# A change to a kernel

A Trainium2 kernel in Tile for eight cores. Each change is traced through the code before it is run; then its result is given, and at the end why.

## The inputs

From the reference program:

~~~python
D_MODEL = 2048
BATCH = 1
SEQ = 256
DEPTH = 2
N_MIXERS = 2
N_HEADS = 16
HEAD_DIM = D_MODEL // N_HEADS
ATTN_WIDTH = N_HEADS * HEAD_DIM
MOBA_BLOCK = 256
MOBA_TOPK = 3
Q_CHUNK = 8
ROPE_THETA = 10000.0
CONV_WIDTH = D_MODEL
CONV_K = 31
RMS_EPS = 1e-6
LN_EPS = 1e-5
NEG = -1e30
N_ATTN_LAYERS = (DEPTH + 1) // 2
N_CONV_LAYERS = DEPTH // 2
kernel_name = "hybrid_moba_conformer_sandwich"
_drawn_inputs = setup_float32
def setup_float32(seed: int = 0) -> dict:
    key = jax.random.key(0)
    ks = jax.random.split(key, 16)
    f32 = jnp.float32
    nrm = lambda k, shape, scale: jax.random.normal(k, shape, f32) * scale
    return {
        "x": nrm(ks[0], (BATCH, SEQ, D_MODEL), 1.0),
        "pre_norm_g": 1.0 + nrm(ks[1], (DEPTH, D_MODEL), 0.05),
        "post_norm_g": 1.0 + nrm(ks[2], (DEPTH, D_MODEL), 0.05),
        "attn_w_in": nrm(ks[3], (N_ATTN_LAYERS, D_MODEL, 4 * ATTN_WIDTH), D_MODEL ** -0.5),
        "attn_w_out": nrm(ks[4], (N_ATTN_LAYERS, ATTN_WIDTH, D_MODEL), ATTN_WIDTH ** -0.5),
        "conv_w_in": nrm(ks[5], (N_CONV_LAYERS, D_MODEL, 3 * CONV_WIDTH), D_MODEL ** -0.5),
        "conv_b_in": nrm(ks[6], (N_CONV_LAYERS, 2 * CONV_WIDTH), 0.02),
        "conv_w_dw": nrm(ks[7], (N_CONV_LAYERS, CONV_K, CONV_WIDTH), CONV_K ** -0.5),
        "conv_b_dw": nrm(ks[8], (N_CONV_LAYERS, CONV_WIDTH), 0.02),
        "conv_ln_g": 1.0 + nrm(ks[9], (N_CONV_LAYERS, CONV_WIDTH), 0.05),
        "conv_ln_b": nrm(ks[10], (N_CONV_LAYERS, CONV_WIDTH), 0.02),
        "conv_w_out": nrm(ks[11], (N_CONV_LAYERS, CONV_WIDTH, D_MODEL), CONV_WIDTH ** -0.5),
        "conv_b_out": nrm(ks[12], (N_CONV_LAYERS, D_MODEL), 0.02),
    }
def setup_float32(seed=0):
    import zlib
    import numpy as np
    out = dict(_drawn_inputs(seed))
    spreads = {}
    factors = {'conv_b_in': 4.332, 'conv_ln_b': 4.847}
    for name, (base, spread) in spreads.items():
        noise = np.random.default_rng([zlib.crc32(name.encode()), seed]).standard_normal(out[name].shape)
        drawn = base * np.exp(spread * noise) if base else spread * noise
        out[name] = __import__('jax').numpy.asarray(drawn.astype(out[name].dtype))
    for name, factor in factors.items():
        out[name] = (out[name] * factor).astype(out[name].dtype)
    return out
def setup_inputs():
    return {k: jnp.asarray(v).astype(jnp.bfloat16) for k, v in setup_float32(0).items()}
~~~

## The kernel

This version passes the check below. Lines that stand in the diff are not repeated here, as marked.

~~~python
import math
import ml_dtypes
import numpy as np
import concourse.bass as bass
from concourse import mybir
BF = mybir.dt.bfloat16
F32 = mybir.dt.float32
ACTF = mybir.ActivationFunctionType
ALU = mybir.AluOpType
AX = mybir.AxisListType
# ... lines 11 to 17 stand in the diff
def _tables():
    p = np.arange(128)
    ident = np.eye(128)
    mask = np.where(p[None, :] > p[:, None], -1e30, 0.0)
    perm = np.zeros((128, 128))
    perm[(p + 64) % 128, p] = 1.0
    m32 = 0.5 * (p[:, None] % 32 == np.arange(32)[None, :])
    e0 = np.zeros((128, 32))
    e0[0, :] = 1.0
    inv = 1.0 / (10000.0 ** (np.arange(64) * 2.0 / 128.0))
    ang = np.arange(256)[None, :] * inv[:, None]
    cos = np.concatenate([np.cos(ang), np.cos(ang)], 0)
    sin = np.concatenate([-np.sin(ang), np.sin(ang)], 0)
    b = np.concatenate([ident, mask, perm, m32, e0, cos, sin], 1).astype(ml_dtypes.bfloat16)
    g128 = (p[:, None] % 32 == p[None, :] % 32).astype(np.float32)
    f = np.concatenate([ident, g128, np.ones((128, 128))], 1).astype(np.float32)
    return b, f
def kernel(tc, ins, outs):
    nc = tc.nc
    G = [list(range(8))]
    tb, tf = _tables()
    tabb = nc.inline_tensor(tb, name="tabb")
    tabf = nc.inline_tensor(tf, name="tabf")
    out = outs[0]
    x = ins["x"]
    w0 = ins["attn_w_in"][0].rearrange("(k p) n -> p k n", p=128)
    wo0 = ins["attn_w_out"][0].rearrange("(k p) n -> p k n", p=128)
    w1 = ins["conv_w_in"][0].rearrange("(k p) n -> p k n", p=128)
    wo1 = ins["conv_w_out"][0].rearrange("(k p) n -> p k n", p=128)
# ... lines 47 to 77 stand in the diff
        m32 = cb[:, 384:416]
        e0 = cb[:, 416:448]
        cosT = cb[:, 448:704]
# ... lines 81 to 131 stand in the diff
        nc.vector.memset(eps6[:], 1e-6)
        eps5 = T([128, 1], "eps5", F32)
        nc.vector.memset(eps5[:], 1e-5)
        U = [T([128, 4, 284], f"U{m}") for m in range(2)]
        for m in range(2):
# ... lines 137 to 157 stand in the diff
            for c in range(4):
                tp = P([128, 4, 256], f"t{c % 2}", "tp", BF)
                for k in range(4):
                    for t in range(2):
# ... lines 162 to 176 stand in the diff
                tmp = T(shape, nm, F32)
                nc.scalar.activation(tmp[:], src, ACTF.Ln, bias=eps[0:shape[0], :], scale=1.0 / n)
                nc.scalar.activation(dst, tmp[:], ACTF.Exp, scale=-0.5)
            r0 = T([128, 2], "r0", F32)
            rsqrt(r0[:], ss[:], 2048, eps6, [128, 2], "lnr0")
            r0w = T([128, 2, 128], "r0w", F32)
            nc.vector.tensor_copy(r0w[:], r0[:].unsqueeze(2).broadcast_to([128, 2, 128]))
            r0p = P([128, 256], "m0", "r0p")
            for t in range(2):
                nc.tensor.matmul(r0p[:, t * 128:(t + 1) * 128], r0w[:, t, :], identf, start=True, stop=True)
            r0b = T([128, 256], "r0b", F32)
            nc.vector.tensor_copy(r0b[:], r0p[:])
            pq = [P([128, 2, 256], "a0", "pq"), P([128, 2, 256], "a1", "pk")]
            for k in range(16):
                for i in range(2):
                    for h in range(2):
# ... lines 193 to 210 stand in the diff
                raw = T([128, 2, 256], f"qraw{i}")
                nc.vector.tensor_tensor(raw[:], pq[i][:], bc2(r0b[:]), ALU.mult)
                sw = P([128, 2, 256], f"m{i}", "sw")
                nc.tensor.matmul(
                    sw[:].rearrange("p a b -> p (a b)"), perm, raw[:].rearrange("p a b -> p (a b)"),
                    start=True, stop=True)
                ra = T([128, 2, 256], f"ra{i}")
                nc.vector.tensor_tensor(ra[:], raw[:], bc2(cosT), ALU.mult)
                rb = T([128, 2, 256], f"rb{i}")
                nc.vector.tensor_tensor(rb[:], sw[:], bc2(sinT), ALU.mult)
                rr = T([128, 2, 256], f"rr{i}")
                nc.vector.tensor_tensor(rr[:], ra[:], rb[:], ALU.add)
                qk.append(rr)
            qr, kr = qk
            Pt = []
            for qt in range(2):
                n = 128 * (qt + 1)
                S = P([128, 2, n], f"t{qt}", f"S{qt}")
                for h in range(2):
                    nc.tensor.matmul(
                        S[:, h, :], qr[:, h, qt * 128:(qt + 1) * 128], kr[:, h, 0:n],
                        start=(h == 0), stop=False, skip_group_check=True)
                    nc.tensor.matmul(
                        S[:, h, qt * 128:(qt + 1) * 128], ident, maskU,
                        start=False, stop=True, skip_group_check=True)
                mx = T([128, 2], f"mx{qt}", F32)
                nc.vector.tensor_reduce(mx[:], S[:], AX.X, ALU.max)
                nm = T([128, 2], f"nm{qt}", F32)
                nc.vector.tensor_scalar(nm[:], mx[:], -scale, None, ALU.mult)
                pe_ = T([128, 2, n], f"pe{qt}")
                sm = T([128, 2], f"sm{qt}", F32)
                for h in range(2):
                    nc.scalar.activation(
                        pe_[:, h, :], S[:, h, :], ACTF.Exp, bias=nm[:, h:h + 1], scale=scale,
                        accum_out=sm[:, h:h + 1])
                rs = T([128, 2], f"rs{qt}", F32)
                nc.vector.reciprocal(rs[:], sm[:])
                pn = T([128, 2, n], f"pn{qt}")
# ... lines 249 to 385 stand in the diff
                    for j in range(4):
                        nc.tensor.matmul(
                            pcv[32 * j:32 * j + 32, :], Wc[:, (c * 4 + j) * 8 + q, :],
# ... lines 389 to 461 stand in the diff
                out=out[0, :, 512 * j:512 * j + 512].rearrange("(r t) c -> t r c", r=8),
                in_=fin[32 * j:32 * j + 32, :, :])
~~~

## The check

Each version is built for the chip and then run in the instruction-level simulator with its race detector on. The run must end, and the outputs must be finite and agree with the reference within bounds. A version can fail by a data race, a semaphore race, a deadlock, NaN or inf, wrong values, a read of memory that it has not written, or a refusal by the build. The simulator fills memory that was never written with NaN and refuses most reads of bytes that still belong to an earlier tile. Tile gives a tile its slot at its first write; tiles of one tag take their slots in the order in which the code first writes them, while other ready work may be reordered; a deadlock over slots is found when the kernel is built.

## Change 1, to the kernel above

~~~diff
--- before.py
+++ after.py
@@ -11,7 +11,7 @@
 ALLC = ("core_a", "core_b", "hbm")
 def input_shard_spec():
     return {
-        "attn_w_out": (None, None, ALLC),
+        "attn_w_out": (None, ALLC, None),
         "conv_w_dw": (None, None, ALLC),
         "conv_b_dw": (None, ALLC),
     }
@@ -47,31 +47,30 @@
     scale = 128.0 ** -0.5
     pid = nc.sync.partition_id()
     pida = nc.scalar.partition_id()
-    pidv = nc.vector.partition_id()
+    pidp = nc.gpsimd.partition_id()
     with tc.sbuf_pool(name="sb", bufs=1) as sb, tc.psum_pool(name="ps", bufs=1) as pp:
         def T(shape, name, dt=BF, tag=None):
             return sb.tile(shape, dt, name=name, tag=tag or name)
         def P(shape, tag, name, dt=F32):
             return pp.tile(shape, dt, name=name, tag=tag)
-        xin = T([128, 2, 2048], "xin", tag="xin")
+        xin = T([128, 2, 2048], "xin")
+        xo = T([32, 2048], "xo")
         cb = T([128, 960], "cb")
         cf = T([128, 384], "cf", F32)
-        vs = T([72, 128], "vs")
+        vs = T([84, 128], "vs")
         W0 = T([128, 16, 4, 256], "W0")
-        WO0 = T([128, 16, 256], "WO0")
+        WO0 = T([128, 2, 2048], "WO0")
         W1 = T([128, 16, 3, 256], "W1")
         WO1b = T([128, 8, 2048], "WO1b")
         gfin = T([128, 512], "gfin")
-        Adw = T([64, 128], "Adw")
-        oz0 = T([128, 8, 256], "oz0")
-        oz1 = T([128, 8, 256], "oz1")
-        yr = T([128, 2, 8, 256], "yr")
-        yr0 = yr[:, 0, :, :]
-        yr1 = yr[:, 1, :, :]
-        fin = yr[:].rearrange("p a b c -> p (a b c)").rearrange("p (r f) -> p r f", r=8)
-        st8 = T([8, 256], "st8", F32)
-        s2all = T([1, 8, 32], "s2all", F32)
-        RX = T([128, 8, 4, 32], "RX")
+        Aq = T([8, 4, 256], "Aq")
+        RYf = T([128, 4, 8, 128], "RYf")
+        RY = [RYf[:, i, :, :] for i in range(4)]
+        fin = RYf[:].rearrange("p a b c -> p (a b c)").rearrange("p (r f) -> p r f", r=8)
+        XA = [T([128, 8, 256], f"XA{i}") for i in range(2)]
+        r2all = T([128, 8, 32], "r2all", F32)
+        RU = T([128, 8, 64], "RU")
+        RZ = T([128, 8, 64], "RZ")
         ident = cb[:, 0:128]
         maskU = cb[:, 128:256]
         perm = cb[:, 256:384]
@@ -81,51 +80,51 @@
         sinT = cb[:, 704:960]
         identf = cf[:, 0:128]
         g128 = cf[:, 128:256]
-        onesf = cf[:, 256:384]
         xv = x[0].rearrange("(t p) c -> p t c", p=128)
-        for c in range(4):
+        kp = lambda ap: ap.rearrange("(k p) -> k p", p=128)
+        def ldx(c):
             nc.sync.dma_start(out=xin[:, :, c * 512:(c + 1) * 512], in_=xv[:, :, c * 512:(c + 1) * 512])
+        def ldw0(i, c, n):
+            nc.sync.dma_start(
+                out=W0[:, n * c:n * c + n, i, :], in_=w0[:, n * c:n * c + n, bass.ds(pid * 256 + 2048 * i, 256)])
         nc.scalar.dma_start(out=cb[:], in_=tabb[:, :])
-        kp = lambda ap: ap.rearrange("(k p) -> k p", p=128)
-        nc.scalar.dma_start(out=vs[0:32, :], in_=ins["pre_norm_g"][:, :].rearrange("l (k p) -> (l k) p", p=128))
-        for c in range(4):
-            nc.sync.dma_start(
-                out=W0[:, 4 * c:4 * c + 4, 0, :], in_=w0[:, 4 * c:4 * c + 4, bass.ds(pid * 256, 256)])
-            nc.sync.dma_start(
-                out=W0[:, 4 * c:4 * c + 4, 1, :], in_=w0[:, 4 * c:4 * c + 4, bass.ds(pid * 256 + 2048, 256)])
+        nc.gpsimd.dma_start(out=vs[0:32, :], in_=ins["pre_norm_g"][:, :].rearrange("l (k p) -> (l k) p", p=128))
+        ldx(0)
+        ldx(1)
+        ldw0(0, 0, 4)
+        ldw0(1, 0, 4)
+        ldx(2)
+        ldx(3)
+        for c in range(1, 4):
+            ldw0(0, c, 4)
+            ldw0(1, c, 4)
+        nc.gpsimd.dma_start(out=vs[32:48, :], in_=kp(ins["conv_ln_g"][0]))
+        nc.gpsimd.dma_start(out=vs[48:64, :], in_=kp(ins["conv_ln_b"][0]))
+        nc.gpsimd.dma_start(out=vs[64:80, :], in_=kp(ins["post_norm_g"][0]))
+        nc.gpsimd.dma_start(out=vs[80:82, :], in_=kp(ins["conv_b_dw"][0]))
+        vs2 = T([4, 128], "vs2")
+        for i in range(2):
+            nc.gpsimd.dma_start(
+                out=vs2[2 * i:2 * i + 2, :], in_=kp(ins["conv_b_in"][0])[bass.ds(pidp * 2 + 16 * i, 2), :])
         nc.scalar.dma_start(out=cf[:], in_=tabf[:, :])
-        nc.scalar.dma_start(out=vs[32:48, :], in_=kp(ins["conv_ln_g"][0]))
-        nc.scalar.dma_start(out=vs[48:64, :], in_=kp(ins["conv_ln_b"][0]))
-        nc.scalar.dma_start(out=vs[64:66, :], in_=kp(ins["post_norm_g"][0])[bass.ds(pida * 2, 2), :])
-        nc.scalar.dma_start(out=vs[66:68, :], in_=kp(ins["conv_b_in"][0])[bass.ds(pida * 2, 2), :])
-        nc.scalar.dma_start(out=vs[68:70, :], in_=kp(ins["conv_b_in"][0])[bass.ds(pida * 2 + 16, 2), :])
-        nc.scalar.dma_start(out=vs[70:72, :], in_=kp(ins["conv_b_dw"][0]))
-        for i in (2, 3):
+        nc.scalar.dma_start(out=xo[:], in_=x[0, bass.ds(pida * 32, 32), :])
+        nc.gpsimd.memset(Aq[:], 0.0)
+        wd = ins["conv_w_dw"][0]
+        nc.gpsimd.dma_start(out=Aq[0:7, :, :], in_=wd[0:28, :].rearrange("(q s) c -> q s c", s=4))
+        nc.gpsimd.dma_start(out=Aq[7:8, 0:3, :], in_=wd[28:31, :].unsqueeze(0))
+        for i in (3, 2):
             for c in range(2):
-                nc.sync.dma_start(
-                    out=W0[:, 8 * c:8 * c + 8, i, :],
-                    in_=w0[:, 8 * c:8 * c + 8, bass.ds(pid * 256 + 2048 * i, 256)])
+                ldw0(i, c, 8)
         nc.sync.dma_start(out=WO0[:], in_=wo0)
         for c in range(4):
             for i in range(3):
                 nc.sync.dma_start(
                     out=W1[:, 4 * c:4 * c + 4, i, :],
                     in_=w1[:, 4 * c:4 * c + 4, bass.ds(pid * 256 + 2048 * i, 256)])
-        nc.gpsimd.memset(Adw[:], 0.0)
-        wd = ins["conv_w_dw"][0]
-        for j in range(8):
-            nc.gpsimd.dma_start(
-                out=Adw[8 * j:8 * j + 7, :].rearrange("q (s c) -> q s c", s=4),
-                in_=wd[0:28, 32 * j:32 * j + 32].rearrange("(q s) c -> q s c", s=4))
-            nc.gpsimd.dma_start(
-                out=Adw[8 * j + 7:8 * j + 8, 0:96].rearrange("q (s c) -> q s c", s=3),
-                in_=wd[28:31, 32 * j:32 * j + 32].unsqueeze(0))
         for j in range(4):
             nc.gpsimd.dma_start(
                 out=gfin[32 * j:32 * j + 32, :],
                 in_=ins["post_norm_g"][1:2, 512 * j:512 * j + 512].broadcast_to([32, 512]))
-        for c in range(4):
-            nc.sync.dma_start(out=WO1b[:, 2 * c:2 * c + 2, :], in_=wo1[:, 8 + 2 * c:10 + 2 * c, :])
         onesb = T([128, 128], "onesb")
         nc.vector.memset(onesb[:], 1.0)
         eps6 = T([128, 1], "eps6", F32)
@@ -137,21 +136,23 @@
             nc.gpsimd.memset(U[m][:], 0.0)
         with tc.collective(
             replica_groups=G,
-            shared_outs=[oz0[:], oz1[:], yr[:], st8[:], s2all[:], RX[:].rearrange("p r a b -> p r (a b)")],
-            sems=8,
+            shared_outs=[t[:] for t in [RYf] + XA + [r2all, RU, RZ]],
+            sems=10,
         ) as cc:
-            def ag(k, dst, src, pat="R p f -> S p R f", acq=None):
-                inc = cc.remote_dma_broadcast_einops(dst, src, remote_sem=cc.sems[k], repeat=pat)
-                cc.wait_inc(cc.sems[k], inc, acquire=[acq if acq is not None else dst])
-            vps = P([128, 72], "m1", "vps", BF)
-            nc.tensor.transpose(vps[:], vs[:], ident[0:72, 0:72])
-            vT = T([128, 72], "vT", F32)
-            nc.vector.tensor_copy(vT[:], vps[:])
-            g0 = lambda k: vT[:, k:k + 1]
-            g1 = lambda k: vT[:, 16 + k:17 + k]
-            bgh = T([128, 2], "bgh", F32)
-            nc.vector.tensor_scalar(bgh[:], vT[:, 68:70], 0.5, None, ALU.mult)
-            xT = T([128, 16, 256], "xT")
+            nsem = iter(range(10))
+            def ag(dst, src, pat="R p f -> S p R f"):
+                sem = cc.sems[next(nsem)]
+                inc = cc.remote_dma_broadcast_einops(dst, src, remote_sem=sem, repeat=pat)
+                cc.wait_inc(sem, inc, acquire=[dst])
+            def a2a(dst, src):
+                sem = cc.sems[next(nsem)]
+                inc = cc.remote_dma_broadcast_einops(dst, src, remote_sem=sem, rearrange="R p S f -> S p R f")
+                cc.wait_inc(sem, inc, acquire=[dst])
+            g0p = P([128, 32], "m1", "g0p", BF)
+            nc.tensor.transpose(g0p[:], vs[0:32, :], ident[0:32, 0:32])
+            gT = T([128, 32], "gT", F32)
+            nc.vector.tensor_copy(gT[:], g0p[:])
+            g1 = lambda k: gT[:, 16 + k:17 + k]
             xg = T([128, 16, 256], "xg")
             ss8 = T([128, 8], "ss8", F32)
             junk = T([128, 512], "junk")
@@ -162,15 +163,22 @@
                         nc.tensor.transpose(
                             tp[:, k, t * 128:(t + 1) * 128],
                             xin[:, t, (4 * c + k) * 128:(4 * c + k + 1) * 128], ident)
-                nc.scalar.copy(xT[:, 4 * c:4 * c + 4, :], tp[:])
-                for k in range(4):
-                    nc.vector.tensor_scalar(
-                        xg[:, 4 * c + k, :], xT[:, 4 * c + k, :], g0(4 * c + k), None, ALU.mult)
+                nc.vector.tensor_tensor(
+                    xg[:, 4 * c:4 * c + 3, :], tp[:, 0:3, :],
+                    gT[:, 4 * c:4 * c + 3].unsqueeze(2).broadcast_to([128, 3, 256]), ALU.mult)
+                nc.scalar.activation(
+                    xg[:, 4 * c + 3, :], tp[:, 3, :], ACTF.Copy, scale=gT[:, 4 * c + 3:4 * c + 4])
             for c in range(4):
                 for t in range(2):
-                    nc.vector.scalar_tensor_tensor(
-                        junk[:], xin[:, t, c * 512:(c + 1) * 512], 1.0, xin[:, t, c * 512:(c + 1) * 512],
-                        ALU.mult, ALU.mult, accum_out=ss8[:, t * 4 + c:t * 4 + c + 1])
+                    if c < 2:
+                        nc.vector.scalar_tensor_tensor(
+                            junk[:], xin[:, t, c * 512:(c + 1) * 512], 1.0, xin[:, t, c * 512:(c + 1) * 512],
+                            ALU.mult, ALU.mult, accum_out=ss8[:, t * 4 + c:t * 4 + c + 1])
+                    else:
+                        junk2 = T([128, 512], "junk2")
+                        nc.scalar.activation(
+                            junk2[:], xin[:, t, c * 512:(c + 1) * 512], ACTF.Square,
+                            accum_out=ss8[:, t * 4 + c:t * 4 + c + 1])
             ss = T([128, 2], "ss", F32)
             nc.vector.tensor_reduce(ss[:], ss8[:].rearrange("p (t c) -> p t c", t=2), AX.X, ALU.add)
             def rsqrt(dst, src, n, eps, shape, nm):
@@ -193,18 +201,6 @@
                         nc.tensor.matmul(
                             pq[i][:, h, :], W0[:, k, i, h * 128:(h + 1) * 128], xg[:, k, :],
                             start=(k == 0 and h == 0), stop=(k == 15), skip_group_check=True)
-            pv = P([128, 2, 256], "a2", "pv")
-            for k in range(16):
-                for t in range(2):
-                    nc.tensor.matmul(
-                        pv[:, t, :], xg[:, k, t * 128:(t + 1) * 128], W0[:, k, 2, :],
-                        start=(k == 0 and t == 0), stop=(k == 15), skip_group_check=True)
-            pz = P([128, 2, 256], "a3", "pz")
-            for k in range(16):
-                for h in range(2):
-                    nc.tensor.matmul(
-                        pz[:, h, :], W0[:, k, 3, h * 128:(h + 1) * 128], xg[:, k, :],
-                        start=(k == 0 and h == 0), stop=(k == 15), skip_group_check=True)
             bc2 = lambda ap: ap.unsqueeze(1).broadcast_to([128, 2, 256])
             qk = []
             for i in range(2):
@@ -249,137 +245,186 @@
                 for h in range(2):
                     nc.vector.tensor_scalar(pn[:, h, :], pe_[:, h, :], rs[:, h:h + 1], None, ALU.mult)
                 Pt.append(pn)
-            vv = T([128, 2, 256], "vv")
-            for t in range(2):
-                nc.scalar.activation(vv[:, t, :], pv[:, t, :], ACTF.Copy, scale=r0[:, t:t + 1])
+            pts = []
+            for h in range(2):
+                ptp = P([128, 3, 128], f"m{h}", "ptp", BF)
+                nc.tensor.transpose(ptp[:, 0, :], Pt[0][:, h, :], ident)
+                nc.tensor.transpose(ptp[:, 1, :], Pt[1][:, h, 0:128], ident)
+                nc.tensor.transpose(ptp[:, 2, :], Pt[1][:, h, 128:256], ident)
+                pt_ = T([128, 3, 128], f"pts{h}")
+                nc.vector.tensor_copy(pt_[:], ptp[:])
+                pts.append(pt_)
+            pz = P([128, 2, 256], "a3", "pz")
+            for k in range(16):
+                for h in range(2):
+                    nc.tensor.matmul(
+                        pz[:, h, :], W0[:, k, 3, h * 128:(h + 1) * 128], xg[:, k, :],
+                        start=(k == 0 and h == 0), stop=(k == 15), skip_group_check=True)
             zr = T([128, 2, 256], "zr")
             nc.vector.scalar_tensor_tensor(zr[:], pz[:], 0.5, bc2(r0b[:]), ALU.mult, ALU.mult)
             zt = T([128, 2, 256], "zt")
             nc.scalar.activation(zt[:], zr[:], ACTF.Tanh)
             sz0 = T([128, 2, 256], "sz0")
             nc.vector.scalar_tensor_tensor(sz0[:], zt[:], 1.0, zr[:], ALU.add, ALU.mult)
-            ozr = [oz0, oz1]
+            pv = P([128, 2, 256], "a2", "pv")
+            for k in range(16):
+                for t in range(2):
+                    nc.tensor.matmul(
+                        pv[:, t, :], xg[:, k, t * 128:(t + 1) * 128], W0[:, k, 2, :],
+                        start=(k == 0 and t == 0), stop=(k == 15), skip_group_check=True)
+            vv = T([128, 2, 256], "vv")
+            for t in range(2):
+                nc.scalar.activation(vv[:, t, :], pv[:, t, :], ACTF.Copy, scale=r0[:, t:t + 1])
+            oz = []
             for h in range(2):
-                ptp = P([128, 3, 128], f"m{h}", "ptp", BF)
-                nc.tensor.transpose(ptp[:, 0, :], Pt[0][:, h, :], ident)
-                nc.tensor.transpose(ptp[:, 1, :], Pt[1][:, h, 0:128], ident)
-                nc.tensor.transpose(ptp[:, 2, :], Pt[1][:, h, 128:256], ident)
-                pts = T([128, 3, 128], f"pts{h}")
-                nc.vector.tensor_copy(pts[:], ptp[:])
                 O = P([128, 256], f"a{h}", "O")
                 hs = slice(h * 128, (h + 1) * 128)
-                nc.tensor.matmul(O[:, 0:256], vv[:, 0, hs], pts[:, 0:2, :].rearrange("p a b -> p (a b)"),
+                nc.tensor.matmul(O[:, 0:256], vv[:, 0, hs], pts[h][:, 0:2, :].rearrange("p a b -> p (a b)"),
                                  start=True, stop=False, skip_group_check=True)
-                nc.tensor.matmul(O[:, 128:256], vv[:, 1, hs], pts[:, 2, :],
+                nc.tensor.matmul(O[:, 128:256], vv[:, 1, hs], pts[h][:, 2, :],
                                  start=False, stop=True, skip_group_check=True)
                 ozh = T([128, 256], f"ozh{h}")
                 nc.vector.tensor_tensor(ozh[:], O[:], sz0[:, h, :], ALU.mult)
-                ag(h, ozr[h][:], ozh[:])
+                oz.append(ozh)
             WO1a = T([128, 8, 2048], "WO1a", tag="W0")
-            for c in range(4):
-                nc.sync.dma_start(out=WO1a[:, 2 * c:2 * c + 2, :], in_=wo1[:, 2 * c:2 * c + 2, :])
-            for k in range(16):
-                wk = W1[:, k, :, :].rearrange("p a b -> p (a b)")
-                if k % 8 < 5:
-                    nc.vector.tensor_scalar(wk, wk, g1(k), None, ALU.mult)
-                else:
-                    nc.scalar.activation(wk, wk, ACTF.Copy, scale=g1(k))
-            py = [P([128, 256], f"t{m}", "py") for m in range(2)]
-            for h in range(2):
-                for m in range(2):
-                    for R in range(8):
-                        nc.tensor.matmul(
-                            py[m][:], WO0[:, 2 * R + h, m * 128:(m + 1) * 128], ozr[h][:, R, :],
-                            start=(h == 0 and R == 0), stop=(h == 1 and R == 7))
-            ysq = T([128, 2, 256], "ysq")
-            ygp = T([128, 2, 256], "ygp")
-            pst = P([1, 256], "m0", "pst")
-            yrr = [yr0, yr1]
-            for m in range(2):
-                nc.scalar.activation(ysq[:, m, :], py[m][:], ACTF.Square)
-                nc.vector.tensor_scalar(ygp[:, m, :], py[m][:], vT[:, 64 + m:65 + m], None, ALU.mult)
-                nc.tensor.matmul(pst[:], onesb[:, 0:1], ysq[:, m, :], start=(m == 0), stop=(m == 1))
-                if m == 0:
-                    ag(2, yr0, ygp[:, 0, :])
-            strow = T([1, 256], "strow", F32)
-            nc.vector.tensor_copy(strow[:], pst[:])
-            ag(4, st8[:], strow[:], pat="R p f -> S (R p) f")
-            ag(3, yr1, ygp[:, 1, :])
-            r1p = P([128, 256], "m1", "r1p")
-            nc.tensor.matmul(r1p[:], onesf[0:8, :], st8[:], start=True, stop=True)
-            r1b = T([128, 256], "r1b")
-            rsqrt(r1b[:], r1p[:], 2048, eps6, [128, 256], "lnr1")
-            hn = T([128, 8, 2, 256], "hn", tag="xg")
-            xTv = xT[:].rearrange("p (r m) t -> p r m t", m=2)
-            tmpy = T([128, 8, 2, 256], "tmpy", tag="xin")
-            bo = T([128, 2048], "bo", tag="WO0")
-            nc.gpsimd.memset(bo[:], 0.0)
-            nc.gpsimd.dma_start(out=bo[0:1, :], in_=ins["conv_b_out"][:, :])
-            for m in range(2):
-                for rr_ in range(0, 8, 2):
-                    nc.vector.tensor_tensor(
-                        tmpy[:, rr_:rr_ + 2, m, :], yrr[m][:, rr_:rr_ + 2, :], bc2(r1b[:]), ALU.mult)
-                    nc.vector.tensor_tensor(
-                        hn[:, rr_:rr_ + 2, m, :], tmpy[:, rr_:rr_ + 2, m, :], xTv[:, rr_:rr_ + 2, m, :], ALU.add)
-            korder = [(R, m) for m in range(2) for R in range(8)]
-            pag = [P([128, 2, 256], "a0", "pag0"), P([128, 2, 256], "a1", "pag1")]
-            for c in range(2):
-                for n_, (R, m) in enumerate(korder):
-                    for i in range(2):
-                        nc.tensor.matmul(
-                            pag[c][:, i, :], W1[:, 2 * R + m, i, c * 128:(c + 1) * 128], hn[:, R, m, :],
-                            start=(n_ == 0 and i == 0), stop=(n_ == 15), skip_group_check=True)
-            pz1 = P([128, 2, 256], "a2", "pz1")
-            for n_, (R, m) in enumerate(korder):
-                for c in range(2):
-                    nc.tensor.matmul(
-                        pz1[:, c, :], W1[:, 2 * R + m, 2, c * 128:(c + 1) * 128], hn[:, R, m, :],
-                        start=(n_ == 0 and c == 0), stop=(n_ == 15), skip_group_check=True)
-            hown = T([128, 16, 32], "hown")
-            nc.vector.tensor_copy(
-                hown[:], hn[:].rearrange("p r m t -> p (r m) t")[:, :, bass.ds(pidv * 32, 32)])
-            X1 = P([128, 512], "a3", "X1")
-            for j in range(4):
-                for c in range(4):
-                    nc.tensor.matmul(
-                        X1[32 * j:32 * j + 32, c * 128:(c + 1) * 128], hown[:, 4 * j + c, :], ident,
-                        start=(c == 0), stop=(c == 3), skip_group_check=True)
-            x1s = T([128, 512], "x1s", F32)
-            nc.vector.tensor_copy(x1s[:], X1[:])
-            xacc = T([128, 1], "xacc", F32)
-            nc.scalar.activation(junk[:], x1s[:], ACTF.Square, accum_out=xacc[:])
-            s2p = P([1, 32], "m0", "s2p")
-            nc.tensor.matmul(s2p[:], xacc[:], g128[:, 0:32], start=True, stop=True)
-            s2r = T([1, 32], "s2r", F32)
-            nc.vector.tensor_copy(s2r[:], s2p[:])
-            ag(5, s2all[:], s2r[:])
-            r2p = P([128, 256], "m1", "r2p")
-            nc.tensor.matmul(r2p[:], onesf[0:1, :], s2all[:].rearrange("p a b -> p (a b)"), start=True, stop=True)
-            r2b = T([128, 256], "r2b", F32)
-            rsqrt(r2b[:], r2p[:], 2048, eps6, [128, 256], "lnr2")
-            wqp = P([128, 64], "m0", "wqp", BF)
-            nc.tensor.transpose(wqp[:], Adw[:], ident[0:64, 0:64])
+            wo1k = lambda k: WO1b[:, k - 8, :] if k >= 8 else WO1a[:, k, :]
+            def ldwo1(ks, evt):
+                for k in ks:
+                    nc.gpsimd.tensor_copy(wo1k(k)[0:1, 0:1], evt)
+                    nc.sync.dma_start(out=wo1k(k), in_=wo1[:, k, :])
+            bank = 0
+            for ch in range(4):
+                snd = T([128, 8, 4, 32], f"snd{ch % 2}")
+                for half in range(2):
+                    py = P([128, 2, 256], f"a{(2 + bank) % 4}", "py")
+                    bank += 1
+                    for c2 in range(2):
+                        ct = ch * 4 + half * 2 + c2
+                        for h in range(2):
+                            nc.tensor.matmul(
+                                py[:, c2, :], WO0[:, h, ct * 128:(ct + 1) * 128], oz[h][:],
+                                start=(c2 == 0 and h == 0), stop=(h == 1), skip_group_check=True)
+                    dst = snd[:, :, 2 * half:2 * half + 2, :]
+                    src = py[:].rearrange("p c (s t) -> p s c t", s=8)
+                    if half == 0:
+                        nc.scalar.copy(dst, src)
+                    else:
+                        nc.vector.tensor_copy(dst, src)
+                a2a(RY[ch], snd[:].rearrange("p s c t -> p s (c t)"))
+            vps = P([128, 82], "m0", "vps", BF)
+            nc.tensor.transpose(vps[:], vs[0:82, :], ident[0:82, 0:82])
+            vT = T([128, 82], "vT", F32)
+            nc.vector.tensor_copy(vT[:], vps[:])
+            vps2 = P([128, 4], "m1", "vps2", BF)
+            nc.tensor.transpose(vps2[:], vs2[:], ident[0:4, 0:4])
+            vT2 = T([128, 4], "vT2", F32)
+            nc.vector.tensor_copy(vT2[:], vps2[:])
+            bgh = T([128, 2], "bgh", F32)
+            nc.vector.tensor_scalar(bgh[:], vT2[:, 2:4], 0.5, None, ALU.mult)
+            xop = P([128, 16, 32], "m0", "xop", BF)
+            for k in range(16):
+                nc.tensor.transpose(xop[:, k, :], xo[:, k * 128:(k + 1) * 128], ident[0:32, 0:32])
+            xoT = T([128, 16, 32], "xoT")
+            nc.vector.tensor_copy(xoT[:], xop[:])
+            gx = [T([128, 16, 32], f"gx{i}") for i in range(2)]
+            for i in range(2):
+                nc.gpsimd.tensor_copy(
+                    gx[i][:], vT[:, 32 + 16 * i:48 + 16 * i].unsqueeze(2).broadcast_to([128, 16, 32]))
+            wqp = P([128, 64], "m1", "wqp", BF)
+            Aq2 = T([8, 8, 4, 32], "Aq2")
+            nc.gpsimd.tensor_copy(Aq2[:], Aq[:].rearrange("q s (j c) -> q j s c", j=8))
+            for j in range(8):
+                nc.tensor.transpose(wqp[:, 8 * j:8 * j + 8], Aq2[:, j, :, :].rearrange("q s c -> q (s c)"), ident[0:8, 0:8])
             wq = T([128, 64], "wq")
             nc.vector.tensor_copy(wq[:], wqp[:])
             Wc = T([128, 64, 32], "Wc")
             nc.gpsimd.tensor_tensor(
                 Wc[:], m32.unsqueeze(1).broadcast_to([128, 64, 32]),
                 wq[:].unsqueeze(2).broadcast_to([128, 64, 32]), ALU.mult)
-            send = T([128, 8, 4, 32], "send")
-            pc = []
+            yT = P([128, 16, 32], "t0", "yT")
+            ysq = T([128, 16, 32], "ysq")
+            ygp = T([128, 16, 32], "ygp")
+            pst = P([128, 32], "m1", "pst")
+            for ch in range(4):
+                cs = slice(4 * ch, 4 * ch + 4)
+                for R in range(8):
+                    nc.tensor.matmul(
+                        yT[:, cs, :], ident, RY[ch][:, R, :],
+                        start=(ch == 0 and R == 0), stop=(R == 7), skip_group_check=True)
+                nc.scalar.activation(ysq[:, cs, :], yT[:, cs, :], ACTF.Square)
+                nc.vector.tensor_tensor(
+                    ygp[:, cs, :], yT[:, cs, :],
+                    vT[:, 64 + 4 * ch:68 + 4 * ch].unsqueeze(2).broadcast_to([128, 4, 32]), ALU.mult)
+                for c in range(4):
+                    nc.tensor.matmul(
+                        pst[:], onesb[:], ysq[:, 4 * ch + c, :],
+                        start=(ch == 0 and c == 0), stop=(ch == 3 and c == 3))
+            ldwo1((8, 9), ysq[0:1, 12, 0:1])
+            r1 = T([128, 32], "r1")
+            rsqrt(r1[:], pst[:], 2048, eps6, [128, 32], "lnr1")
+            x1 = T([128, 16, 32], "x1")
+            yr_ = T([128, 16, 32], "yr_")
+            for h in range(2):
+                hs = slice(8 * h, 8 * h + 8)
+                nc.vector.tensor_tensor(
+                    yr_[:, hs, :], ygp[:, hs, :], r1[:].unsqueeze(1).broadcast_to([128, 8, 32]), ALU.mult)
+                nc.vector.tensor_tensor(x1[:, hs, :], yr_[:, hs, :], xoT[:, hs, :], ALU.add)
+                ag(XA[h][:], x1[:, hs, :].rearrange("p c t -> p (c t)"))
+            x1q = T([128, 16, 32], "x1q")
+            nc.scalar.activation(x1q[:], x1[:], ACTF.Square)
+            s2p = P([128, 32], "m0", "s2p")
+            for k in range(16):
+                nc.tensor.matmul(s2p[:], onesb[:], x1q[:, k, :], start=(k == 0), stop=(k == 15))
+            r2o = T([128, 32], "r2o", F32)
+            rsqrt(r2o[:], s2p[:], 2048, eps6, [128, 32], "lnr2")
+            ag(r2all[:], r2o[:])
+            r2b = r2all[:].rearrange("p r t -> p (r t)")
+            ldwo1(range(10, 16), XA[1][0:1, 0, 0:1])
+            ldwo1(range(0, 4), XA[1][0:1, 0, 0:1])
+            for k in range(16):
+                wk = W1[:, k, :, :].rearrange("p a b -> p (a b)")
+                nc.vector.tensor_scalar(wk, wk, g1(k), None, ALU.mult)
+            hv = lambda k: XA[k // 8][:, :, 32 * (k % 8):32 * (k % 8) + 32]
+            pag = [P([128, 2, 256], "a0", "pag0"), P([128, 2, 256], "a1", "pag1")]
+            pz1 = P([128, 2, 256], "a2", "pz1")
+            def mm_ag(c, ks):
+                for k in ks:
+                    for i in range(2):
+                        nc.tensor.matmul(
+                            pag[c][:, i, :], W1[:, k, i, c * 128:(c + 1) * 128], hv(k),
+                            start=(k == 0 and i == 0), stop=(k == 15), skip_group_check=True)
+            mm_ag(0, range(0, 8))
+            mm_ag(1, range(0, 8))
+            mm_ag(0, range(8, 16))
+            mm_ag(1, range(8, 16))
+            for k in range(16):
+                for c in range(2):
+                    nc.tensor.matmul(
+                        pz1[:, c, :], W1[:, k, 2, c * 128:(c + 1) * 128], hv(k),
+                        start=(k == 0 and c == 0), stop=(k == 15), skip_group_check=True)
+            X1 = P([128, 512], "a3", "X1")
+            for j in range(4):
+                for c in range(4):
+                    nc.tensor.matmul(
+                        X1[32 * j:32 * j + 32, c * 128:(c + 1) * 128], x1[:, 4 * j + c, :], ident,
+                        start=(c == 0), stop=(c == 3), skip_group_check=True)
+            x1s = T([128, 512], "x1s")
+            nc.scalar.copy(x1s[:], X1[:])
+            sendu = T([128, 8, 2, 32], "sendu")
+            sendz = T([128, 8, 2, 32], "sendz")
             for c in range(2):
                 tt = T([128, 2, 256], f"tt{c}")
-                nc.vector.tensor_tensor(tt[:], pag[c][:], bc2(r2b[:]), ALU.mult)
+                nc.vector.tensor_tensor(tt[:], pag[c][:], bc2(r2b), ALU.mult)
                 th = T([128, 256], f"th{c}")
                 nc.scalar.activation(th[:], tt[:, 1, :], ACTF.Tanh, bias=bgh[:, c:c + 1], scale=0.5)
                 av = T([128, 256], f"av{c}")
-                nc.vector.tensor_scalar(av[:], tt[:, 0, :], vT[:, 66 + c:67 + c], None, ALU.add)
+                nc.vector.tensor_scalar(av[:], tt[:, 0, :], vT2[:, c:c + 1], None, ALU.add)
                 u2 = T([128, 256], f"u2{c}")
                 nc.vector.scalar_tensor_tensor(u2[:], th[:], 1.0, av[:], ALU.add, ALU.mult)
                 for s in range(4):
                     L = min(256, 254 + s)
                     for j in range(4):
-                        eng = nc.vector.tensor_copy if (s + j) % 2 else nc.gpsimd.tensor_copy
+                        eng = nc.scalar.copy if (s + j) % 4 == 0 else nc.vector.tensor_copy
                         eng(U[c][32 * s:32 * s + 32, j, 30 - s:30 - s + L], u2[32 * j:32 * j + 32, 0:L])
                 pcv = P([128, 256], f"t{c}", "pcv")
                 for q in range(8):
@@ -389,73 +434,80 @@
                             U[c][:, j, 4 * q:4 * q + 256],
                             start=(q == 0), stop=(q == 7), skip_group_check=True)
                 nc.vector.tensor_scalar(
-                    send[:, :, c, :], pcv[:].rearrange("p (s t) -> p s t", s=8), vT[:, 70 + c:71 + c], None, ALU.add)
-            zr1 = T([128, 2, 256], "zr1")
-            nc.vector.scalar_tensor_tensor(zr1[:], pz1[:], 0.25, bc2(r2b[:]), ALU.mult, ALU.mult)
-            zt1 = T([128, 2, 256], "zt1")
+                    sendu[:, :, c, :], pcv[:].rearrange("p (s t) -> p s t", s=8), vT[:, 80 + c:81 + c], None, ALU.add)
+            a2a(RU[:], sendu[:].rearrange("p s c t -> p s (c t)"))
+            zr1 = T([128, 2, 256], "zr1", tag="zr")
+            nc.vector.scalar_tensor_tensor(zr1[:], pz1[:], 0.25, bc2(r2b), ALU.mult, ALU.mult)
+            zt1 = T([128, 2, 256], "zt1", tag="zt")
             nc.scalar.activation(zt1[:], zr1[:], ACTF.Tanh, scale=2.0)
             for c in range(2):
                 nc.vector.scalar_tensor_tensor(
-                    send[:, :, 2 + c, :], zt1[:, c, :].rearrange("p (s t) -> p s t", s=8), 1.0,
+                    sendz[:, :, c, :], zt1[:, c, :].rearrange("p (s t) -> p s t", s=8), 1.0,
                     zr1[:, c, :].rearrange("p (s t) -> p s t", s=8), ALU.add, ALU.mult)
-            rx3 = RX[:].rearrange("p r a b -> p r (a b)")
-            inc = cc.remote_dma_broadcast_einops(
-                rx3, send[:].rearrange("p r a b -> p r (a b)"), remote_sem=cc.sems[6],
-                rearrange="R p S f -> S p R f")
-            cc.wait_inc(cc.sems[6], inc, acquire=[rx3])
-            usq = T([128, 8, 2, 2, 32], "usq")
-            nc.vector.tensor_copy(usq[:, :, :, 0, :], RX[:, :, 0:2, :])
-            nc.vector.tensor_tensor(usq[:, :, :, 1, :], RX[:, :, 0:2, :], RX[:, :, 0:2, :], ALU.mult)
-            pls = P([128, 64], "m0", "pls")
-            for k in range(16):
-                nc.tensor.matmul(
-                    pls[:], onesb[:], usq[:, k // 2, k % 2, :, :].rearrange("p a b -> p (a b)"),
-                    start=(k == 0), stop=(k == 15))
-            mu = T([128, 32], "mu", F32)
-            nc.vector.tensor_scalar(mu[:], pls[:, 0:32], 1.0 / 2048, None, ALU.mult)
+            a2a(RZ[:], sendz[:].rearrange("p s c t -> p s (c t)"))
+            ldwo1(range(4, 8), RZ[0:1, 0, 0:1])
+            ru = RU[:].rearrange("p r (c t) -> p (r c) t", c=2)
+            rz = RZ[:].rearrange("p r (c t) -> p (r c) t", c=2)
+            pls = P([128, 2, 32], "m0", "pls")
+            usq = T([128, 16, 32], "usq", tag="rr1")
+            nc.vector.tensor_tensor(usq[:], ru, ru, ALU.mult)
+            for k in range(16):
+                nc.tensor.matmul(pls[:, 0, :], onesb[:], ru[:, k, :],
+                                 start=(k == 0), stop=(k == 15), skip_group_check=True)
+            mu = T([128, 32], "mu")
+            nc.vector.tensor_scalar(mu[:], pls[:, 0, :], 1.0 / 2048, None, ALU.mult)
+            muf = T([128, 32], "muf", F32)
+            nc.vector.tensor_scalar(muf[:], pls[:, 0, :], 1.0 / 2048, None, ALU.mult)
             m2 = T([128, 32], "m2", F32)
-            nc.vector.tensor_tensor(m2[:], mu[:], mu[:], ALU.mult)
+            nc.vector.tensor_tensor(m2[:], muf[:], muf[:], ALU.mult)
+            for k in range(16):
+                nc.tensor.matmul(pls[:, 1, :], onesb[:], usq[:, k, :],
+                                 start=False, stop=(k == 15), skip_group_check=True)
             var = T([128, 32], "var", F32)
-            nc.vector.scalar_tensor_tensor(var[:], pls[:, 32:64], 1.0 / 2048, m2[:], ALU.mult, ALU.subtract)
+            nc.vector.scalar_tensor_tensor(var[:], pls[:, 1, :], 1.0 / 2048, m2[:], ALU.mult, ALU.subtract)
             nc.vector.tensor_scalar(var[:], var[:], 0.0, None, ALU.max)
-            rstd = T([128, 32], "rstd", F32)
+            rstd = T([128, 32], "rstd")
             rsqrt(rstd[:], var[:], 1, eps5, [128, 32], "lnv")
-            shp = [128, 8, 2, 32]
-            bcm = lambda ap: ap.unsqueeze(1).unsqueeze(1).broadcast_to(shp)
-            gk = lambda o: vT[:, o:o + 16].rearrange("p (r m) -> p r m", m=2).unsqueeze(3).broadcast_to(shp)
-            u1 = T(shp, "lu1", F32)
-            nc.vector.tensor_tensor(u1[:], RX[:, :, 0:2, :], bcm(mu[:]), ALU.subtract)
-            nc.vector.tensor_tensor(u1[:], u1[:], bcm(rstd[:]), ALU.mult)
-            nc.vector.tensor_tensor(u1[:], u1[:], gk(32), ALU.mult)
-            v1 = T(shp, "lv1")
-            nc.vector.tensor_tensor(v1[:], u1[:], gk(48), ALU.add)
-            tl = T(shp, "ltl")
-            nc.scalar.activation(tl[:], v1[:], ACTF.Tanh, scale=0.5)
-            w2 = T(shp, "lw2")
-            nc.vector.scalar_tensor_tensor(w2[:], tl[:], 1.0, v1[:], ALU.add, ALU.mult)
-            uz = T(shp, "uz")
-            nc.vector.tensor_tensor(uz[:], w2[:], RX[:, :, 2:4, :], ALU.mult)
+            bo = T([1, 2048], "bo", tag="xo")
+            nc.gpsimd.dma_start(out=bo[:], in_=ins["conv_b_out"][:, :])
             Y = P([128, 512], "a0", "Y")
             for j in range(4):
-                nc.tensor.matmul(Y[32 * j:32 * j + 32, :], e0, bo[:, 512 * j:512 * j + 512],
+                nc.tensor.matmul(Y[32 * j:32 * j + 32, :], onesb[0:1, 0:32], bo[:, 512 * j:512 * j + 512],
                                  start=True, stop=False, skip_group_check=True)
-            for n_, k in enumerate(list(range(8, 16)) + list(range(8))):
-                wo = WO1b[:, k - 8, :] if k >= 8 else WO1a[:, k, :]
-                for j in range(4):
-                    nc.tensor.matmul(
-                        Y[32 * j:32 * j + 32, :], uz[:, k // 2, k % 2, :], wo[:, 512 * j:512 * j + 512],
-                        start=False, stop=(n_ == 15), skip_group_check=True)
+            d0 = T([128, 16, 32], "d0", tag="qraw0")
+            dg = T([128, 16, 32], "dg", tag="qraw1")
+            dr = T([128, 16, 32], "dr", tag="ra0")
+            v1 = T([128, 16, 32], "lv1", tag="ra1")
+            tl = T([128, 16, 32], "ltl", tag="rb0")
+            vz = T([128, 16, 32], "lvz", tag="rb1")
+            uz = T([128, 16, 32], "uz", tag="rr0")
+            bcm = lambda ap: ap.unsqueeze(1).broadcast_to([128, 8, 32])
+            halves = [slice(8, 16), slice(0, 8)]
+            for hs in halves:
+                nc.vector.tensor_tensor(d0[:, hs, :], ru[:, hs, :], bcm(mu[:]), ALU.subtract)
+                nc.vector.tensor_tensor(dg[:, hs, :], d0[:, hs, :], gx[0][:, hs, :], ALU.mult)
+            for n_, hs in enumerate(halves):
+                nc.vector.tensor_tensor(dr[:, hs, :], dg[:, hs, :], bcm(rstd[:]), ALU.mult)
+                nc.vector.tensor_tensor(v1[:, hs, :], dr[:, hs, :], gx[1][:, hs, :], ALU.add)
+                nc.scalar.activation(tl[:, hs, :], v1[:, hs, :], ACTF.Tanh, scale=0.5)
+                nc.vector.tensor_tensor(vz[:, hs, :], v1[:, hs, :], rz[:, hs, :], ALU.mult)
+                nc.vector.scalar_tensor_tensor(uz[:, hs, :], tl[:, hs, :], 1.0, vz[:, hs, :], ALU.add, ALU.mult)
+                for k in range(hs.start, hs.stop):
+                    for j in range(4):
+                        nc.tensor.matmul(
+                            Y[32 * j:32 * j + 32, :], uz[:, k, :], wo1k(k)[:, 512 * j:512 * j + 512],
+                            start=False, stop=(k == 7), skip_group_check=True)
             yacc = T([128, 1], "yacc", F32)
             nc.scalar.activation(junk[:], Y[:], ACTF.Square, accum_out=yacc[:])
             fp = P([128, 1], "m1", "fp")
             nc.tensor.matmul(fp[:], g128, yacc[:], start=True, stop=True)
+            yg = T([128, 512], "yg", F32, tag="xin")
+            nc.vector.tensor_tensor(yg[:], Y[:], gfin[:], ALU.mult)
             rf = T([128, 1], "rf", F32)
             rsqrt(rf[:], fp[:], 2048, eps6, [128, 1], "lnf")
-            yn = T([128, 512], "yn", F32)
-            nc.vector.scalar_tensor_tensor(yn[:], Y[:], rf[:], gfin[:], ALU.mult, ALU.mult)
-            of = T([128, 512], "of")
-            nc.vector.tensor_tensor(of[:], yn[:], x1s[:], ALU.add)
-            ag(7, fin, of[:])
+            of = T([128, 512], "of", tag="sz0")
+            nc.vector.scalar_tensor_tensor(of[:], yg[:], rf[:], x1s[:], ALU.mult, ALU.add)
+            ag(fin, of[:])
         for j in range(4):
             eng = (nc.sync, nc.scalar)[j % 2]
             eng.dma_start(
~~~

### Trace

1. The hunks in order.
- Spec: `attn_w_out` is sharded on rows instead of columns.
- Setup: `pidp` is on gpsimd. New tiles are `xo`, `Aq`, `RYf` with views `RY` and `fin`, `XA`, `r2all`, `RU`, `RZ`. `WO0` becomes [128,2,2048] and `vs` has 84 rows.
- Loads are reordered. `vs2` is new, and the early wo1 loads are gone.
- Collective: six shared outputs, `sems=10`, and helpers `ag` and `a2a`.
- Front: `gT`, `xg` straight from PSUM, and squares split over two engines.
- Attention: `pz` and `pv` move later. The out-projection now makes partial sums, exchanged into `RY`.
- Middle: token-sharded norm and residual, then gathers into `XA` and `r2all`. `ldwo1` loads the weights late.
- Conv tail: `RU` and `RZ` exchanges, statistics in two groups of one bank, reused SBUF tags, and `fin` gathered from `of`.

2. Weight shapes. The row shard leaves 256 rows, so `rearrange("(k p) n -> p k n", p=128)` gives [128,2,2048], which is `WO0`. The W0 columns begin at `pid * 256`, so a core owns heads 2pid and 2pid+1, and `WO0[:, h, ...]` matches `oz[h]`. Each core forms a partial y over all 2048 columns, so a sum over eight cores is needed. Step 6 looks for it.

3. Are rows of `vs` read unwritten? The DMAs fill 0:32, 32:48, 48:64, 64:80 and 80:82. The reads are `vs[0:32, :]` and `vs[0:82, :]`, so rows 82 and 83 are never touched. `vs2` gets rows 0:2 and 2:4 at blocks 2pid and 2pid+16, and `bgh` takes `vT2[:, 2:4]` as the gate half. The depthwise bias is at columns 80 and 81, which is what `vT[:, 80 + c:81 + c]` reads.

4. Depthwise weights. `Aq` is zeroed, then rows 0:7 receive taps 0..27 and row 7 receives taps 28..30. Slot s=3 of row 7 remains zero. `Aq2` holds q, j, s, c. The transpose for j puts partition s*32+c into column 8j+q. `Wc` is read at `(c * 4 + j) * 8 + q`. For c=1, j=3, q=7 that is 63, the last block. `Wc` uses `wq` column 63, and j runs 0..7, so the columns close. GpSimd handles only SBUF here.

5. Semaphores. The four `a2a(RY[ch])` take 0..3, the two XA gathers 4 and 5, `r2all` 6, `RU` 7, `RZ` 8 and `fin` 9. Ten calls meet `iter(range(10))` and `sems=10`. None is used twice, so increments of two exchanges cannot satisfy each other's wait.

6. Exchange layout. For ch=0, half=0, ct is 0,1. For ch=1, half=1, ct is 6,7. The last are 14,15. `src` splits 256 tokens as s=8 by t=32, and `dst` takes c slots 2*half and 2*half+1. The received `RY[ch][:, R, :]` is 128 wide as (c t). Eight matmuls by `ident` add R=0..7 into `yT[:, cs, :]`, which is the required cross-core sum. `xo` holds tokens pid*32 onward, so the residual adds matching tokens.

7. Does one start flag suffice in `yT`? The tile is 16*32*4 = 2048 bytes, exactly one bank. The first write is ch=0, R=0 with start, which clears the bits for the whole bank in all four quadrants. At ch=1, R=0 start is false on clear bits and overwrites; R=1..7 add. This agrees with the Trainium skill's PSUM page on `has_written`. ScalarE and VectorE reads of the previous columns share the bank with the next PE writes, but they are accesses to one tile, which Tile orders by bank.

8. `pls` looks more delicate: `pls[:, 1, :]` never has start. Could it run before the group that clears? Its writes must follow the VectorE reads for `mu` and `muf` in the same bank, and those follow the matmuls of `pls[:, 0, :]`. The k=0 start there clears columns 32..63 too, so the second group's first write overwrites.

9. PSUM tags. a0 goes pq, O, py, py, pag0, Y; a1 similarly without Y; a2 pv, py, py, pz1; a3 pz, py, py, X1. m0 goes r0p, sw, ptp, vps, xop, s2p, pls; m1 g0p, sw, ptp, vps2, wqp, pst, fp. t0 goes tp, S0, yT, pcv. The question is whether a tile waits for one whose reader comes later. O on a0 waits for `raw`, already formed. `pst` waits for the copy to `wq`, written earlier. `pcv` on t0 waits for `ygp`. Y on a0 waits for `tt`. No wait points forward. Eight tags make eight banks.

10. SBUF tag reuse. `WO1a` takes W0's slot, first written by `ldwo1(range(0, 4), ...)`, after `pz` and `pv`. `usq` on rr1 and `uz` on rr0 follow the S matmuls. `bo` on xo follows the `xop` transposes. `yg` on xin is 2048 bytes in 8192. `of` on sz0 fits 1024. Readers of all the older tiles are traced earlier. For `ldwo1`, the one-element copy into a weight row and then the DMA over it are a tracked write pair; indices 8,9, 10..15, 0..3, 4..7 cover all sixteen.

11. Space. The large tiles declared first come to about 137 KB. The work tiles (U, xg, q/k temporaries, snd, Wc, gx, Aq2, tail) add about 64 KB, giving near 201,000 bytes against about 212,992. The margin exceeds 5 KiB.

12. Remote overwrite of `RYf` through `fin`. Can a peer's `of` land before this core has read RY? A peer's fin send needs Y, hence RZ from every core. This core's RZ send needs `r2all`, so its own `r2o`, from x1, from `yT`, from all RY reads. The chain closes. `fin` is [128,8,512], and 4*8*128 = 4096 elements agree.

13. `snd{ch % 2}` is reused at ch=2 while the send of ch=0 may still read it. The source is a tracked operand of the remote DMA, and `wait_inc` acquires only `RY[0]`. The release of the slot then rests on Tile's tracking of that DMA's read. The printed lines do not show the helper's inside, so some risk stays here.

14. Conv input. `hv(k)` picks `XA[k // 8][:, :, 32*(k%8) : +32]`, [128,8,32], tokens R*32+t, 256 moving columns. For k=0, 9 and 15 the halves are 0, 1, 1 and the offsets 0, 32, 224. The output operand is [128,256]; the element counts agree though the ranks differ. `yT[:, cs, :]` against a flat 128 is the same kind. The Trainium skill does not say whether a builder compares ranks. `g1(k)` reads gT 16..31, written from rows 16:32. W1 is scaled before the matmuls that read it.

15. Tail arithmetic. `d0*g*rstd + b` is the layer norm. (tanh+1)*v*z keeps the former product, and z carries the factor 0.25 as before. `mu`, `rstd`, `r1`, `x1s` and the y partials are bf16, each about 0.2 to 0.4 percent, while sums stay in fp32 PSUM and accumulators are F32. The bias matmul is K=1 with ones and starts each quadrant of Y. The last k is 7, so `stop=(k == 7)` fits. ScalarE copies into U shift partitions by multiples of 32 with aligned starts.

16. Weighing. No certain fault was found. The riskiest new access is the write of `fin` over RY, closed by `a2a(RZ[:], ...)` depending on `r2b`. Behind it stand the snd slot reuse, operand ranks and bf16 rounding. The forecast is a pass.

Verdict before the run: it passes the check (chance of passing: 80 in 100).

### Result

The version passed the check.

## Why change 1 passed

A near version failed with a data race:

~~~text
concourse.bass_interp.WorkerRaceCondition: Worker process crashed during simulation: 1 (exit code 1), 2 (exit code 1), 3 (exit code 1), 4 (exit code 1), 5 (exit code 1), 6 (exit code 1), 8 (exit code 1)
Worker 1 raised bass_rust.RaceCondition: Multi-core race on RYf_117: prior op issued by core 0, current op issued by core 6 (detected on core 0)
WRITE(RYf_117) without proper synchronization with prior op READ(RYf_117) which is core 0 Pool instruction #28, but this WRITE is only synchronized with core 0 Pool instructions through #26.
[cut]
~~~

From that version to this one:

~~~diff
--- before.py
+++ after.py
@@ -360,5 +360,5 @@
                         pst[:], onesb[:], ysq[:, 4 * ch + c, :],
                         start=(ch == 0 and c == 0), stop=(ch == 3 and c == 3))
-            ldwo1((8, 9), RY[3][0:1, 0, 0:1])
+            ldwo1((8, 9), ysq[0:1, 12, 0:1])
             r1 = T([128, 32], "r1")
             rsqrt(r1[:], pst[:], 2048, eps6, [128, 32], "lnr1")
~~~

The easiest place to break is `RYf`, which is used twice: it receives the four `a2a(RY[ch], ...)` exchanges, and later the peers push `of` into it through `fin`. A peer may push once it holds every core's `RZ` part, so each local read of `RYf` must come before this core's own `RZ` send.

In the passing version the only reads of `RY` before that push are the PE matmuls into `yT`. They feed `ygp`, `x1`, `r2o` and `r2all`, and `zr1` needs `r2b` before `sendz` goes out.

The near version added Pool reads, `ldwo1((8, 9), RY[3][0:1, 0, 0:1])`. Their results lead only to weight rows 8 and 9, hence to this core's own `Y`. A peer's push does not wait for that `Y`. The message says so: core 6's WRITE to `RYf_117` is ordered with core 0's Pool only through #26, while the READ is #28. The code has no other Pool read of `RYf`, so #28 is one of those two copies. `ysq[0:1, 12, 0:1]` keeps the late trigger but reads a local tile.

`cc.wait_inc` holds this core's later accesses to the buffers in `acquire`, not a peer's writes, so a remote writer needs a dependency chain from each reader. The remaining Pool anchors read `XA[1]` and `RZ`, each the target of one exchange only.

On a chip. No chip run of this version is shown, and a pass in the simulator leaves that open.

The trace in hindsight. The forecast was right. Step 12 decided it: it asked whether a peer's `of` could land before the `RY` reads and closed the question with the chain through `yT`, `x1`, `r2o` and `RZ`. It did not list the engines that read `RY`. In this version they are PE alone, so "all RY reads" holds, but step 10 checked the `ldwo1` anchors only as write pairs. The run settles for the checker the `snd` slot doubt of step 13, the operand ranks of step 14 and the bf16 rounding of step 15. Step 13 rested on the unseen inside of the send helper, and step 14 left the builder's rank rule open.

To carry over. When a receive buffer is reused as the target of a later remote push, list every local reader on every engine, one-element trigger copies included, and follow each to a send that the pushing peer must have received. A reader whose result feeds only this core's later work does not hold back the peer, unless the peer is synchronized with the instructions of the reader's engine through that read or a later one.
